# A change to a kernel

A Trainium2 kernel in Tile for eight cores. Each change is traced through the code before it is run; then its result is given, and at the end why.

## The inputs

From the reference program:

~~~python
D_MODEL = 2048
BATCH = 1
SEQ = 256
DEPTH = 2
MIX = D_MODEL
HALF = MIX // 2
HEAD_DIM = 128
N_HEADS = HALF // HEAD_DIM
POOL_WINDOWS = (2, 4, 8, 16)
POOL_GROUPS = len(POOL_WINDOWS)
POOL_GW = HALF // POOL_GROUPS
MOBA_BLOCK = 256
MOBA_TOPK = 3
MOBA_Q_CHUNK = 64
DSA_TOPK_MAX = 256
DSA_IDX_HEADS = 8
DSA_IDX_DIM = 64
DSA_Q_CHUNK = 128
CONV_WIDTH = 31
N_EVEN = (DEPTH + 1) // 2
N_ODD = DEPTH // 2
EVEN_WIDTHS = (HALF, HALF, HALF, HALF, MIX)
EVEN_IN = 4 * HALF + MIX
ODD_WIDTHS = (HALF, HALF, HALF, DSA_IDX_HEADS * DSA_IDX_DIM, DSA_IDX_HEADS, DSA_IDX_DIM, HALF, HALF, MIX)
ODD_IN = 5 * HALF + DSA_IDX_HEADS * DSA_IDX_DIM + DSA_IDX_HEADS + DSA_IDX_DIM + MIX
EPS = 1e-6
NEG_INF = -1e30
kernel_name = 'hybrid_pool_moba_dsa_conformer_trunk'
_drawn_inputs = setup_float32
def setup_float32(seed: int = 0) -> dict:
    key = jax.random.key(0)
    ks = jax.random.split(key, 18)
    f32 = jnp.float32
    def nrm(k, shape, s):
        return jax.random.normal(k, shape, f32) * s
    return {
        'x': nrm(ks[0], (BATCH, SEQ, D_MODEL), 1.0),
        'c': nrm(ks[1], (BATCH, D_MODEL), 1.0),
        'norm_g': 1.0 + nrm(ks[2], (DEPTH, D_MODEL), 0.02),
        'ada_w': nrm(ks[3], (DEPTH, D_MODEL, 3 * D_MODEL), 0.5 * D_MODEL ** -0.5),
        'ada_b': nrm(ks[4], (DEPTH, 3 * D_MODEL), 0.02),
        'w_out': nrm(ks[5], (DEPTH, MIX, D_MODEL), MIX ** -0.5),
        'ev_w_in': nrm(ks[6], (N_EVEN, D_MODEL, EVEN_IN), D_MODEL ** -0.5),
        'pool_w': nrm(ks[7], (N_EVEN, POOL_GROUPS, POOL_GW, POOL_GW), POOL_GW ** -0.5),
        'pool_scale': 1.0 + nrm(ks[8], (N_EVEN, HALF), 0.1),
        'moba_qn': 1.0 + nrm(ks[9], (N_EVEN, HEAD_DIM), 0.02),
        'moba_kn': 1.0 + nrm(ks[10], (N_EVEN, HEAD_DIM), 0.02),
        'od_w_in': nrm(ks[11], (N_ODD, D_MODEL, ODD_IN), D_MODEL ** -0.5),
        'dsa_qn': 1.0 + nrm(ks[12], (N_ODD, HEAD_DIM), 0.02),
        'dsa_kn': 1.0 + nrm(ks[13], (N_ODD, HEAD_DIM), 0.02),
        'conv_w': nrm(ks[14], (N_ODD, CONV_WIDTH, HALF), CONV_WIDTH ** -0.5),
        'conv_b': nrm(ks[15], (N_ODD, HALF), 0.02),
        'conv_ln_g': 1.0 + nrm(ks[16], (N_ODD, HALF), 0.02),
        'conv_ln_b': nrm(ks[17], (N_ODD, HALF), 0.02),
    }
def setup_float32(seed=0):
    import zlib
    import numpy as np
    out = dict(_drawn_inputs(seed))
    spreads = {}
    factors = {'norm_g': 5.089,
     'ada_b': 2.986,
     'pool_scale': 3.602,
     'moba_qn': 8.0,
     'moba_kn': 8.0,
     'dsa_qn': 8.0,
     'dsa_kn': 8.0,
     'conv_b': 8.0,
     'conv_ln_g': 8.0,
     'conv_ln_b': 8.0}
    for name, (base, spread) in spreads.items():
        noise = np.random.default_rng([zlib.crc32(name.encode()), seed]).standard_normal(out[name].shape)
        drawn = base * np.exp(spread * noise) if base else spread * noise
        out[name] = __import__('jax').numpy.asarray(drawn.astype(out[name].dtype))
    for name, factor in factors.items():
        out[name] = (out[name] * factor).astype(out[name].dtype)
    return out
def setup_inputs():
    return {k: jnp.asarray(v).astype(jnp.bfloat16) for k, v in setup_float32(0).items()}
~~~

## The kernel

This version passes the check below. Parts that the changes do not touch are left out, as marked.

~~~python
import math
import ml_dtypes
import numpy as np
import concourse.bass as bass
from concourse import mybir
RG = [list(range(8))]
F32 = mybir.dt.float32
F32R = mybir.dt.float32r
F16 = mybir.dt.float16
BF16 = mybir.dt.bfloat16
AF = mybir.ActivationFunctionType
ALU = mybir.AluOpType
AX = mybir.AxisListType
C8 = ("core_a", "core_b", "hbm")
NEG = -1e30
YS = 1.0 / 16.0
# ... lines 17 to 28 left out
def _tables():
    pos = np.arange(256)
    dist = (pos[:, None] - pos[None, :]).astype(np.float32)
    bias = np.zeros((8, 256, 256), np.float32)
    band = np.zeros((8, 256, 256), np.float32)
    for h in range(8):
        bias[h] = np.where(dist >= 0, -(2.0 ** -(h + 1)) * dist, NEG)
# ... lines 36 to 39 left out
    caus = np.where(dist >= 0, 0.0, NEG).astype(np.float32).reshape(8, 32, 256)
    return bias.astype(ml_dtypes.bfloat16), band.astype(np.float16), caus
def kernel(tc, ins, outs):
    nc = tc.nc
    bias_t, band_t, caus_t = _tables()
    bias_d = nc.inline_tensor(bias_t, name="tb_bias")
    band_d = nc.inline_tensor(band_t, name="tb_band")
    caus_d = nc.inline_tensor(caus_t, name="tb_caus")
# ... lines 48 to 50 left out
    delt = np.tile(np.eye(32, dtype=np.float32), (4, 1))
    esel_d = nc.inline_tensor(esel.reshape(8, 256), name="tb_esel")
    delt_d = nc.inline_tensor(delt, name="tb_delt")
    sp, aq, gq = nc.sync, nc.scalar, nc.gpsimd
    PE, ACT, DVE, SPE = mybir.EngineType.PE, mybir.EngineType.Activation, mybir.EngineType.DVE, mybir.EngineType.SP
    pid = sp.partition_id()
    pida = aq.partition_id()
    pidv = nc.vector.partition_id()
    act = aq.activation
    V = nc.vector
    G = nc.gpsimd
    mm = nc.tensor.matmul
    SYNC = mybir.DependencyInfo(mybir.DependencyClass.Sync, mybir.DependencyReason.DATA)
    with (
# ... lines 65 to 71 stand in the diff
        def P(name, shape=(128, 512), dt=F32, tag="z", bufs=7):
            return ps.tile(list(shape), dt, name=name, tag=tag, bufs=bufs)
        wlog = []
        def wdma(dst, src, after=None, depth=3):
            i = sp.dma_start(out=dst, in_=src)
            if len(wlog) >= depth:
                tc.add_manual_dep(i.ins, wlog[-depth].ins.name, SYNC, reason="pace")
# ... lines 79 to 84 stand in the diff
        x_n = [T([128, 2048], BF16, f"x_n{t}", tag=f"n{t}") for t in range(2)]
        for t in range(2):
            wdma(x_n[t][:], ins["x"][0, t * 128 : t * 128 + 128, :])
        nc.scalar.add_instruction(
            mybir.InstLoadActFuncSet(name=nc.get_next_instruction_name(), act_func_set_id=6, engine=ACT, ins=[], outs=[])
        )
        aq.dma_start(out=rows[16:20, :], in_=ins["norm_g"][:, :].rearrange("l (t p) -> (l t) p", p=128))
        abv = ins["ada_b"][:, :].rearrange("l (s n) -> (l s) n", s=3)
        for t in range(2):
            aq.dma_start(out=rows[20 + 6 * t : 26 + 6 * t, :], in_=abv[:, bass.ds(pida * 256 + t * 128, 128)])
        rows2 = T([128, 128], BF16, "rows2")
        V.memset(rows2[:], 0.0)
        for i, nm in enumerate(("pool_scale", "moba_qn", "moba_kn", "dsa_qn", "dsa_kn", "conv_b", "conv_ln_g", "conv_ln_b")):
            G.dma_start(out=rows2[32 + i : 33 + i, :], in_=ins[nm][:, :])
        G.dma_start(out=rows2[40:71, :], in_=ins["conv_w"][0])
        ada = {}
        def ada_load(l, s, after=None):
            ada[l, s] = sb.tile([128, 16, 256], BF16, name=f"ada{l}{s}", tag="ada", bufs=3)
            src = ins["ada_w"][l].rearrange("(k p) n -> p k n", p=128)[:, :, bass.ds(pid * 256 + s * 2048, 256)]
            for h in range(2):
                wdma(ada[l, s][:, h * 8 : h * 8 + 8, :], src[:, h * 8 : h * 8 + 8, :], after)
        ada_load(0, 1)
        ada_load(0, 0)
        ev = ins["ev_w_in"][0].rearrange("(k p) n -> p k n", p=128)
        od = ins["od_w_in"][0].rearrange("(k p) n -> p k n", p=128)
        wqk = T([128, 2, 16, 128], BF16, "wqk", tag="s8c")
        wu = T([128, 16, 256], BF16, "wu")
        wv = T([128, 16, 128], BF16, "wv", tag="s4b")
        wg = T([128, 2, 16, 128], BF16, "wg", tag="s8e")
        def ld(dst, src, off, n, after=None, halves=(0, 1)):
            for h in halves:
                wdma(dst[:, h * 8 : h * 8 + 8, :], src[:, h * 8 : h * 8 + 8, bass.ds(pid * n + off, n)], after)
# ... lines 117 to 134 stand in the diff
        V.memset(ones[:], 1.0)
        ones_r = T([128, 128], F32R, "ones_r")
# ... lines 137 to 143 stand in the diff
        V.memset(lnxs[:], -math.log(XS))
        lnxm = T([128, 1], F32, "lnxm")
        V.memset(lnxm[:], math.log(XS))
        one_c = T([128, 1], F32, "one_c")
        V.memset(one_c[:], 1.0)
        def sigmoid_of(dst, xc):
            act(dst, xc, AF.Exp, scale=-1.0)
            act(dst, dst, AF.Ln, bias=one_c[0 : dst.shape[0], :])
            act(dst, dst, AF.Exp, scale=-1.0)
        vp = P("vp", (128, 128), BF16)
        nc.tensor.transpose(vp[:], rows[:], ident_b[:])
        vec = T([128, 32], F32, "vec")
        V.tensor_copy(vec[:], vp[:, 0:32])
        cac = T([128, 16], F32, "cac")
        V.tensor_scalar(cac[:], vec[:, 0:16], -40.0, None, ALU.max)
        ca = T([128, 16], F32, "ca")
        sigmoid_of(ca[:], cac[:])
        V.tensor_tensor(ca[:], ca[:], cac[:], ALU.mult)
        cah = T([128, 16, 2], BF16, "cah")
        V.tensor_copy(cah[:, :, 0], ca[:])
        V.tensor_tensor(cah[:, :, 1], ca[:], cah[:, :, 0], ALU.subtract)
        mod = T([128, 2, 3, 2], F32, "mod")
        def ada_vec(l, s):
            pm = P(f"pm{l}{s}", (128, 2, 2), tag="pm", bufs=1)
            for t in range(2):
                for k in range(16):
                    mm(pm[:, t, :], ada[l, s][:, k, t * 128 : t * 128 + 128], cah[:, k, :], start=k == 0, stop=k == 15)
            V.tensor_reduce(mod[:, l, s, :], pm[:], AX.X, ALU.add)
            for t in range(2):
                o = 20 + 6 * t + l * 3 + s
                V.tensor_tensor(mod[:, l, s, t : t + 1], mod[:, l, s, t : t + 1], vec[:, o : o + 1], ALU.add)
        def mk_a(dst, l):
            V.tensor_scalar(dst, mod[:, l, 1, :], 1.0, None, ALU.add)
            V.tensor_tensor(dst, dst, vec[:, 16 + 2 * l : 18 + 2 * l], ALU.mult)
        ssq = T([128, 2], F32, "ssq")
        junk = T([128, 2048], BF16, "junk", tag="s4")
        junk2 = T([128, 2048], BF16, "junk2", tag="sl")
        act(junk[:], x_n[0][:], AF.Square, accum_out=ssq[:, 0:1])
        V.scalar_tensor_tensor(junk2[:], x_n[1][:], 1.0, x_n[1][:], ALU.mult, ALU.mult, accum_out=ssq[:, 1:2])
        rst = T([128, 2], F32, "rst")
        act(rst[:], ssq[:], AF.Ln, scale=1.0 / 2048, bias=eps[:])
        act(rst[:], rst[:], AF.Exp, scale=-0.5)
        def bcast_row(dst_ps, col2):
            for t in range(2):
                dg = wk.tile([128, 128], F32, name="dg", tag="dg")
# ... lines 189 to 194 stand in the diff
                for t in range(2):
# ... lines 196 to 208 stand in the diff
                if rearrange:
                    inc = cc.remote_dma_broadcast_einops(dst, src, remote_sem=recv, rearrange=pattern)
                else:
                    inc = cc.remote_dma_broadcast_einops(dst, src, remote_sem=recv, repeat=pattern)
                cc.wait_inc(recv, inc, acquire=[dst])
        ada_vec(0, 1)
# ... lines 215 to 253 stand in the diff
        V.tensor_copy(vec2[:], vp2[:])
        qs = T([128, 4], F32, "qs")
        V.tensor_copy(qs[:], vec2[:, 33:37])
        V.tensor_scalar(qs[:, 0:1], vec2[:, 33:34], 128.0 ** -0.5, None, ALU.mult)
        V.tensor_scalar(qs[:, 2:3], vec2[:, 35:36], 128.0 ** -0.5, None, ALU.mult)
# ... lines 259 to 274 stand in the diff
        def qknorm(dst, src, scale_col, nm, extra=None):
            sq = wk.tile([128, 256], F32R, name="sq" + nm, tag="sq")
            act(sq[:], src, AF.Square)
            sp_ = P("ssp" + nm)
            mm(sp_[:, 0:256], ones_r[:], sq[:], start=True, stop=True)
            r = wk.tile([128, 256], F32, name="r" + nm, tag="qr")
            act(r[:], sp_[:, 0:256], AF.Ln, scale=1.0 / 128, bias=eps[:])
            act(r[:], r[:], AF.Exp, scale=-0.5)
            V.scalar_tensor_tensor(dst, src, scale_col, r[:], ALU.mult, ALU.mult)
        class Att:
            def __init__(self, nm, qT, kT):
                self.nm, self.qT, self.kT = nm, qT, kT
                self.pT = T([128, 2, 256], F16, "pT" + nm, tag="pT")
                self.s, self.p = [], []
            def scores(self, last=True):
                for t in range(2):
                    n = 128 * (t + 1)
                    s = P(f"s{self.nm}{t}")
                    mm(s[:, 0:n], self.qT[:, t * 128 : t * 128 + 128], self.kT[:, 0:n], start=True, stop=False)
                    mm(s[:, 0:n], ident_b[:], bias_s[:, t, 0:n], start=False, stop=last)
                    self.s.append(s)
            def mask(self, m):
                for t in range(2):
                    n = 128 * (t + 1)
                    for rr in range(4):
                        mm(self.s[t][:, 0:n], idw[:, 96 - 32 * rr : 224 - 32 * rr], m[:, 4 * t + rr, 0:n], start=False, stop=rr == 3)
            def softmax(self):
                for t in range(2):
                    n = 128 * (t + 1)
                    s = self.s[t]
                    st = wk.tile([128, 4], F32, name=f"st{self.nm}{t}", tag="st")
                    V.tensor_reduce(st[:, 0:1], s[:, 0:n], AX.X, ALU.max, negate=True)
                    p = wk.tile([128, 256], F16, name=f"p{self.nm}{t}", tag="p")
                    act(p[:, 0:n], s[:, 0:n], AF.Exp, bias=st[:, 0:1], accum_out=st[:, 1:2])
                    V.reciprocal(st[:, 2:3], st[:, 1:2])
                    V.tensor_scalar(p[:, 0:n], p[:, 0:n], st[:, 2:3], None, ALU.mult)
                    self.p.append(p)
            def transp(self):
                for t in range(2):
                    pp = P(f"pp{self.nm}{t}", (128, 2, 128), F16)
                    for u in range(t + 1):
                        nc.tensor.transpose(pp[:, u, :], self.p[t][:, u * 128 : u * 128 + 128], ident_h[:])
                    V.tensor_copy(self.pT[:, 0 : t + 1, t * 128 : t * 128 + 128], pp[:, 0 : t + 1, :])
            def out(self, v):
                o = P("o" + self.nm)
                for t in range(2):
                    for u in range(t + 1):
                        mm(o[:, t * 128 : t * 128 + 128], v[:, u, :], self.pT[:, u, t * 128 : t * 128 + 128], start=u == 0, stop=u == t)
                return o
        zg = P("zg")
        gmm(zg, 0, wg[:, 0])
        qT0 = T([128, 256], F32R, "qT0", tag="tA")
        kT0 = T([128, 256], F32R, "kT0", tag="tB")
        qknorm(qT0[:], zq[:, 0:256], qs[:, 0:1], "q0")
        qknorm(kT0[:], zk[:, 0:256], qs[:, 1:2], "k0")
        gmm(zg, 256, wg[:, 1])
        a0 = Att("a0", qT0, kT0)
        a0.scores()
        a0.softmax()
        gc0 = T([128, 512], F32, "gc0", tag="gc")
# ... lines 335 to 341 stand in the diff
            for k in range(16):
                mm(zu[:, t * 256 : t * 256 + 256], hh[:, k, t * 128 : t * 128 + 128], wu[:, k, :], start=k == 0, stop=k == 15)
        V.tensor_copy(us[:].rearrange("p a b -> p (a b)"), zu[:])
        a0.transp()
        zv = P("zv")
        vs = T([128, 2, 128], F16, "vs")
        for t in range(2):
            if t == 1:
                dT = T([128, 2, 256], F16, "dT", tag="tC")
                dp = P("dp")
                for c in range(2):
                    mm(dp[:, c * 256 : c * 256 + 256], us[:, 0, c * 128 : c * 128 + 128], band_s[:, 0, :], start=True, stop=False)
                    mm(dp[:, c * 256 : c * 256 + 256], us[:, 1, c * 128 : c * 128 + 128], band_s[:, 1, :], start=False, stop=True)
                V.tensor_copy(dT[:].rearrange("p a b -> p (a b)"), dp[:])
            for k in range(16):
                mm(zv[:, t * 128 : t * 128 + 128], hh[:, k, t * 128 : t * 128 + 128], wv[:, k, :], start=k == 0, stop=k == 15)
        nc.scalar.copy(vs[:].rearrange("p a b -> p (a b)"), zv[:, 0:256])
        yp = P("yp")
        for c in range(2):
# ... lines 361 to 374 stand in the diff
            for t in range(2):
                nc.tensor.transpose(xop[:, f, t * 128 : t * 128 + 128], xo_n[:, t, f * 128 : f * 128 + 128], ident_b[:])
        nc.scalar.copy(xoT[:], xop[:])
        ada_vec(0, 2)
        gate0 = T([128, 2], F32, "gate0")
        V.tensor_scalar(gate0[:], mod[:, 0, 2, :], 1.0 / YS, None, ALU.mult)
        ada_vec(1, 1)
        A1 = T([128, 2], F32, "A1")
        mk_a(A1[:], 1)
        V.tensor_scalar(A1[:], A1[:], XS, None, ALU.mult)
        xos = [P("xo0"), P("xo1")]
# ... lines 386 to 432 stand in the diff
        act(lnv[:], stp[:, 0:256], AF.Ln, scale=1.0 / 2048, bias=eps[:])
        sd1 = T([128, 256], F32, "sd1")
        act(sd1[:], lnv[:], AF.Exp, scale=0.5, bias=lnxm[:])
        rs1 = T([128, 256], F32, "rs1")
# ... lines 437 to 443 stand in the diff
        V.scalar_tensor_tensor(qi[:], sd1[64:128, :], bpi[64:128, :], zi[64:128, 0:256], ALU.mult, ALU.add)
        qg = T([64, 8, 32], F32, "qg")
        allgather(qg[:], qi[:].rearrange("p (s f) -> p s f", s=8), "R p S f -> S p R f", rearrange=True, stream="m")
        ki = T([64, 256], F32, "ki")
        V.scalar_tensor_tensor(ki[:], sd1[0:64, :], bpi[0:64, :], zi[0:64, 0:256], ALU.mult, ALU.add)
        V.tensor_tensor(ki[:], ki[:], rs1[0:64, :], ALU.mult)
        xow = T([128, 2, 2, 8, 34], F16, "xow")
# ... lines 451 to 457 stand in the diff
                mm(wp[0:8, 0:34], wix[:, 2 * r + f, 0:8], xow[:, 0, f, r, :], start=(f, r) == (0, 0), stop=False)
        for f in range(2):
            for r in range(8):
                mm(wp[0:8, 0:32], wix[:, 2 * r + f, 0:8], xow[:, 1, f, r, 0:32], start=False, stop=(f, r) == (1, 7))
        bpw = T([8, 1], F32, "bpw")
        V.tensor_reduce(bpw[:], wp[0:8, 32:34], AX.X, ALU.add)
# ... lines 464 to 499 stand in the diff
        src = score
        for i in range(8):
            m8 = wk.tile([32, 8], F32, name=f"m8{i}", tag="m8")
            V.max(m8[:], src[:])
            V.match_replace(work[:], m8[:], src[:], -3.0e38)
            src = work
        mskb = T([32, 256], BF16, "mskb")
# ... lines 507 to 591 stand in the diff
        nc.scalar.copy(gb1[:], gp[:, 0:256])
        x1n = T([128, 2, 256], F32, "x1n", tag="xoT")
        xnp = P("xnp", (128, 2, 256))
        for t in range(2):
            for f in range(2):
                nc.tensor.transpose(xnp[:, t, f * 128 : f * 128 + 128], x1[:, f, t * 128 : t * 128 + 128], ident[:])
        V.tensor_copy(x1n[:], xnp[:])
        xf = [P("xf0"), P("xf1")]
        for t in range(2):
            for r in range(8):
                mm(xf[t][:, 0:256], yg1[1][:, r, t * 128 : t * 128 + 128], wo[1][:, 8 + r, :], start=r == 0, stop=False)
        ov = outs[0][0].rearrange("(t p) (r n) -> p t r n", p=128, n=256)
        for t in range(2):
            for r in range(8):
                mm(xf[t][:, 0:256], yg1[0][:, r, t * 128 : t * 128 + 128], wo[1][:, r, :], start=False, stop=r == 7)
            tt = wk.tile([128, 256], F32, name="tt", tag="zt")
# ... lines 608 to 613 stand in the diff
~~~

## The check

Each version is built for the chip and then run in the instruction-level simulator with its race detector on. The run must end, and the outputs must be finite and agree with the reference within bounds. A version can fail by a data race, a semaphore race, a deadlock, NaN or inf, wrong values, a read of memory that it has not written, or a refusal by the build. The simulator fills memory that was never written with NaN and refuses most reads of bytes that still belong to an earlier tile. Tile gives a tile its slot at its first write; tiles of one tag take their slots in the order in which the code first writes them, while other ready work may be reordered; a deadlock over slots is found when the kernel is built. The race detector takes semaphore waits and drains, with what follows from them, as order. Queue order serves between TensorE's matmuls and transposes, except in the row-tile case below; on another engine it does not order a compute instruction's write after an earlier compute instruction's read, whatever the distance. It also counts as data races, when nothing orders them, two engines on one PSUM bank and 32-partition quadrant, reads included; two matmuls from different row tiles of one tiling mode into one bank and quadrant; and two Pool instructions in which different Q7 cores both read or both write the same 16 partitions, the cores being counted from each operand's start partition. A wait on an engine's compute instruction covers its earlier compute instructions. Most reads of SBUF or PSUM bytes last written under another tensor's name are refused, padding included.

## Change 1, to the kernel above

~~~diff
--- before.py
+++ after.py
@@ -65,7 +65,7 @@
         tc.tile_pool(name="sb", bufs=1) as sb,
         tc.tile_pool(name="wk", bufs=2) as wk,
         tc.tile_pool(name="ps", bufs=1, space=bass.MemoryType.PSUM) as ps,
-        tc.manual_schedule(engines={PE, SPE}),
+        tc.manual_schedule(engines={PE, SPE, ACT}),
     ):
         def T(shape, dt, name, **k):
             return sb.tile(shape, dt, name=name, **k)
@@ -79,6 +79,11 @@
             if after is not None:
                 tc.add_manual_dep(i.ins, after.ins.name, SYNC, reason="hold")
             wlog.append(i)
+        ident = T([128, 128], F32, "ident")
+        G.memset(ident[:], 1.0)
+        G.affine_select(out=ident[:], in_=ident[:], pattern=[[-1, 128]], compare_op=ALU.is_equal, fill=0.0, base=0, channel_multiplier=1)
+        ident_b = T([128, 128], BF16, "ident_b")
+        V.tensor_copy(ident_b[:], ident[:])
         rows = T([128, 128], BF16, "rows")
         V.memset(rows[:], 0.0)
         aq.dma_start(out=rows[0:16, :], in_=ins["c"][0].rearrange("(k p) -> k p", p=128))
@@ -117,18 +122,12 @@
         ld(wqk[:, 0], ev, 1024, 128, halves=(0,))
         ld(wqk[:, 1], ev, 2048, 128, halves=(0,))
         xo_n = T([128, 2, 256], BF16, "xo_n")
-        aq.dma_start(out=xo_n[:], in_=ins["x"][0].rearrange("(t p) d -> p t d", p=128)[:, :, bass.ds(pida * 256, 256)])
         bias_s = T([128, 2, 256], BF16, "bias_s")
         band_s = T([128, 2, 256], F16, "band_s")
         pw = T([128, 2, 128], BF16, "pw")
         caus_s = T([32, 256], F32, "caus_s")
         esel_s = T([8, 256], F32, "esel_s")
         delt_s = T([128, 32], F32, "delt_s")
-        ident = T([128, 128], F32, "ident")
-        G.memset(ident[:], 1.0)
-        G.affine_select(out=ident[:], in_=ident[:], pattern=[[-1, 128]], compare_op=ALU.is_equal, fill=0.0, base=0, channel_multiplier=1)
-        ident_b = T([128, 128], BF16, "ident_b")
-        V.tensor_copy(ident_b[:], ident[:])
         ident_h = T([128, 128], F16, "ident_h")
         V.tensor_copy(ident_h[:], ident[:])
         ones = T([128, 128], F32, "ones")
@@ -137,7 +136,7 @@
         V.tensor_copy(ones_r[:], ones[:])
         idw = T([32, 224], BF16, "idw")
         V.memset(idw[:], 0.0)
-        V.tensor_copy(idw[:, 96:128], ident[0:32, 0:32])
+        V.tensor_scalar(idw[:, 96:128], ident[0:32, 0:32], NEG, None, ALU.mult)
         eps = T([128, 1], F32, "eps")
         V.memset(eps[:], 1e-6)
         lnxs = T([128, 1], F32, "lnxs")
@@ -189,6 +188,7 @@
                 V.tensor_scalar(dg[:], ident[:], col2[:, t : t + 1], None, ALU.mult)
                 mm(dst_ps[:, t * 128 : t * 128 + 128], ones[:], dg[:], start=True, stop=True)
         xps = []
+        rp = P("rp")
         for g in range(4):
             xp = P(f"xp{g}", (128, 4, 256), BF16)
             for j in range(4):
@@ -196,13 +196,10 @@
                     k = g * 4 + j
                     nc.tensor.transpose(xp[:, j, t * 128 : t * 128 + 128], x_n[t][:, k * 128 : k * 128 + 128], ident_b[:])
             xps.append(xp)
-        rp = P("rp")
-        bcast_row(rp[:, 0:256], rst)
+            if g == 1:
+                bcast_row(rp[:, 0:256], rst)
         rb = T([128, 256], F32, "rb")
         V.tensor_copy(rb[:], rp[:, 0:256])
-        xh = [T([128, 4, 256], F32, f"xh{g}", tag=f"h{g}") for g in range(4)]
-        for g in range(4):
-            V.tensor_tensor(xh[g][:], xps[g][:], rb[:].unsqueeze(1).broadcast_to([128, 4, 256]), ALU.mult)
         def allgather(dst, src, pattern, stream=None, rearrange=None):
             with tc.collective(replica_groups=RG, shared_outs=[dst], sems=1, stream=stream) as cc:
                 (recv,) = cc.sems
@@ -215,39 +212,42 @@
         ada_vec(0, 0)
         mpay = T([128, 4], F32, "mpay")
         mk_a(mpay[:, 0:2], 0)
-        V.tensor_copy(mpay[:, 2:4], mod[:, 0, 0, :])
+        mp = V.tensor_copy(mpay[:, 2:4], mod[:, 0, 0, :])
         mg = T([128, 8, 4], F32, "mg")
         allgather(mg[:], mpay[:], "R p f -> S p R f", stream="m")
+        xh2 = T([128, 8, 256], F32, "xh2", tag="h23")
+        xh = [T([128, 4, 256], F32, f"xh{g}", tag=f"h{g}") for g in range(2)] + [xh2[:, 0:4, :], xh2[:, 4:8, :]]
+        for g in range(4):
+            for i in range(2):
+                V.tensor_tensor(xh[g][:, 2 * i : 2 * i + 2, :], xps[g][:, 2 * i : 2 * i + 2, :], rb[:].unsqueeze(1).broadcast_to([128, 2, 256]), ALU.mult)
+        ld(wqk[:, 0], ev, 1024, 128, halves=(1,))
+        ld(wqk[:, 1], ev, 2048, 128, halves=(1,), after=mp)
+        ld(wg[:, 0], ev, 4096, 128)
+        ld(wg[:, 1], ev, 5120, 128)
+        sp.dma_start(out=bias_s[:], in_=bias_d[bass.ds(pid, 1)].rearrange("o (t p) s -> p (o t) s", p=128))
+        for h in range(2):
+            wdma(wu[:, h * 8 : h * 8 + 8, :], ev[:, h * 8 : h * 8 + 8, bass.ds((pid // 2) * 256, 256)])
+        sp.dma_start(out=band_s[:], in_=band_d[bass.ds(pid, 1)].rearrange("o (t p) s -> p (o t) s", p=128))
+        ld(wv, ev, 3072, 128)
+        sp.dma_start(out=pw[:], in_=ins["pool_w"][0, 0].rearrange("(k p) n -> p k n", p=128))
+        sp.dma_start(out=xo_n[:], in_=ins["x"][0].rearrange("(t p) d -> p t d", p=128)[:, :, bass.ds(pid * 256, 256)])
+        sp.dma_start(out=caus_s[:], in_=caus_d[bass.ds(pid, 1)].rearrange("o q s -> q (o s)"))
+        sp.dma_start(out=esel_s[:], in_=esel_d[:, :])
+        sp.dma_start(out=delt_s[:], in_=delt_d[:, :])
         hh = T([128, 16, 256], F16, "hh", tag="s8b")
         hl = T([128, 16, 256], F16, "hl", tag="s8d")
         zq = P("zq")
         zk = P("zk")
-        H0 = None
         for k in range(16):
             A = mg[:, k // 2, k % 2 : k % 2 + 1]
             B = mg[:, k // 2, 2 + k % 2 : 3 + k % 2]
-            h0 = act(hh[:, k, :], xh[k // 4][:, k % 4, :], AF.Identity, scale=A, bias=B)
+            act(hh[:, k, :], xh[k // 4][:, k % 4, :], AF.Identity, scale=A, bias=B)
             t32 = wk.tile([128, 256], F32, name="t32", tag="t32", bufs=3)
             V.tensor_scalar(t32[:], xh[k // 4][:, k % 4, :], A, B, ALU.mult, ALU.add)
             (G if k % 2 else V).tensor_tensor(hl[:, k, :], t32[:], hh[:, k, :], ALU.subtract)
-            if k == 0:
-                H0 = h0
-                ld(wqk[:, 0], ev, 1024, 128, halves=(1,), after=H0)
-                ld(wqk[:, 1], ev, 2048, 128, halves=(1,))
-                ld(wg[:, 0], ev, 4096, 128)
-                ld(wg[:, 1], ev, 5120, 128)
-                for h in range(2):
-                    wdma(wu[:, h * 8 : h * 8 + 8, :], ev[:, h * 8 : h * 8 + 8, bass.ds((pid // 2) * 256, 256)])
-                ld(wv, ev, 3072, 128)
             for i, z in enumerate((zq, zk)):
                 mm(z[:, 0:256], wqk[:, i, k, :], hh[:, k, :], start=k == 0, stop=False)
                 mm(z[:, 0:256], wqk[:, i, k, :], hl[:, k, :], start=False, stop=k == 15)
-        aq.dma_start(out=bias_s[:], in_=bias_d[bass.ds(pida, 1)].rearrange("o (t p) s -> p (o t) s", p=128))
-        aq.dma_start(out=band_s[:], in_=band_d[bass.ds(pida, 1)].rearrange("o (t p) s -> p (o t) s", p=128))
-        aq.dma_start(out=pw[:], in_=ins["pool_w"][0, 0].rearrange("(k p) n -> p k n", p=128))
-        aq.dma_start(out=caus_s[:], in_=caus_d[bass.ds(pida, 1)].rearrange("o q s -> q (o s)"))
-        aq.dma_start(out=esel_s[:], in_=esel_d[:, :])
-        aq.dma_start(out=delt_s[:], in_=delt_d[:, :])
         vp2 = P("vp2", (128, 128), BF16)
         nc.tensor.transpose(vp2[:], rows2[:], ident_b[:])
         vec2 = T([128, 128], F32, "vec2")
@@ -259,16 +259,15 @@
         pscale = T([128, 1], F32, "pscale")
         V.tensor_scalar(pscale[:], vec2[:, 32:33], YS, None, ALU.mult)
         wo = [T([128, 16, 256], BF16, "wo0"), None]
-        def wo_load(l):
+        def wo_load(l, halves=(0, 1), after=None):
             if l:
                 wo[1] = T([128, 16, 256], BF16, "wo1", tag="s8e")
             src = ins["w_out"][l].rearrange("(k p) n -> p k n", p=128)
-            for h in range(2):
-                wdma(wo[l][:, h * 8 : h * 8 + 8, :], src[:, h * 8 : h * 8 + 8, :])
+            for h in halves:
+                wdma(wo[l][:, h * 8 : h * 8 + 8, :], src[:, h * 8 : h * 8 + 8, :], after)
         ada_load(0, 2)
         ada_load(1, 1)
-        wo_load(0)
-        ada_load(1, 0)
+        wo_load(0, (0,))
         def gmm(z, col, w):
             for k in range(16):
                 mm(z[:, col : col + 256], w[:, k, :], hh[:, k, :], start=k == 0, stop=k == 15)
@@ -335,7 +334,7 @@
         V.tensor_scalar(gc0[:], zg[:], -40.0, None, ALU.max)
         sg0 = T([128, 512], F32, "sg0", tag="sg")
         sigmoid_of(sg0[:], gc0[:])
-        G.tensor_tensor(sg0[:], sg0[:], gc0[:], ALU.mult)
+        V.tensor_tensor(sg0[:], sg0[:], gc0[:], ALU.mult)
         us = T([128, 2, 256], F16, "us", tag="tD")
         zu = P("zu")
         for t in range(2):
@@ -361,14 +360,12 @@
             mm(yp[:, 0:256], pw[:, c, :], dT[:, c, :], start=c == 0, stop=c == 1)
         ypay0 = [T([128, 256], F16, f"ypay0{j}") for j in range(2)]
         yg0 = [T([128, 8, 256], F16, f"yg0{j}", tag=f"n{j}") for j in range(2)]
-        V.scalar_tensor_tensor(ypay0[0][:], yp[:, 0:256], pscale[:], sg0[:, 0:256], ALU.mult, ALU.mult)
+        y00 = V.scalar_tensor_tensor(ypay0[0][:], yp[:, 0:256], pscale[:], sg0[:, 0:256], ALU.mult, ALU.mult)
         allgather(yg0[0][:], ypay0[0][:], "R p f -> S p R f", stream="p")
         o0 = a0.out(vs)
-        V.scalar_tensor_tensor(ypay0[1][:], o0[:, 0:256], YS, sg0[:, 256:512], ALU.mult, ALU.mult)
+        wo_load(0, (1,), after=y00)
+        y01 = V.scalar_tensor_tensor(ypay0[1][:], o0[:, 0:256], YS, sg0[:, 256:512], ALU.mult, ALU.mult)
         allgather(yg0[1][:], ypay0[1][:], "R p f -> S p R f", stream="q")
-        diag = T([128, 31, 128], BF16, "diag", tag="s8c")
-        for j in range(31):
-            G.tensor_scalar(diag[:, j, :], ident[:], vec2[:, 40 + j : 41 + j], None, ALU.mult)
         xoT = T([128, 2, 256], F32, "xoT", tag="xoT")
         xop = P("xop", (128, 2, 256), BF16)
         for f in range(2):
@@ -386,47 +383,52 @@
         for f in range(2):
             for r in range(8):
                 mm(xos[f][:, 0:256], wo[0][:, r, f * 128 : f * 128 + 128], yg0[0][:, r, :], start=r == 0, stop=False)
-        ada_vec(1, 0)
+        diag = T([128, 31, 128], BF16, "diag", tag="s8c")
+        for j in range(31):
+            di = G.tensor_scalar(diag[:, j, :], ident[:], vec2[:, 40 + j : 41 + j], None, ALU.mult)
+            if j == 0:
+                tc.add_manual_dep(di.ins, y01.ins.name, SYNC, reason="later")
         wix = T([128, 16, 136], BF16, "wix")
         wz = T([128, 5, 16, 128], BF16, "wz", tag="s20")
         wzg = T([128, 2, 16, 128], BF16, "wzg", tag="s8d")
-        wdma(wix[:, :, 0:72], od[:, :, 3584:3656])
+        wdma(wix[:, :, 0:72], od[:, :, 3584:3656], y01)
         wdma(wix[:, :, 72:136], od[:, :, bass.ds(pid * 64 + 3072, 64)])
         x1 = T([128, 2, 256], F32, "x1")
         sq1 = T([128, 2, 256], F32R, "sq1", tag="sl")
-        xhi = [T([128, 258], F16, f"xhi{f}") for f in range(2)]
-        xlo = [T([128, 256], F16, f"xlo{f}") for f in range(2)]
+        xhi = [T([128, 256], F16, f"xhi{f}") for f in range(2)]
+        xlo = T([128, 2, 258], F16, "xlo")
         xgh = [T([128, 8, 258], F16, f"xgh{f}", tag=f"h{f}") for f in range(2)]
-        xgl = [T([128, 8, 256], F16, f"xgl{f}", tag=f"h{2 + f}") for f in range(2)]
+        xgl = T([128, 8, 2, 258], F16, "xgl", tag="h23")
         sqp = P("sqp")
         for f in range(2):
             for r in range(8):
                 mm(xos[f][:, 0:256], wo[0][:, 8 + r, f * 128 : f * 128 + 128], yg0[1][:, r, :], start=False, stop=r == 7)
             V.scalar_tensor_tensor(x1[:, f, :], xos[f][:, 0:256], gate0[:, f : f + 1], xoT[:, f, :], ALU.mult, ALU.add)
-            act(xhi[f][:, 0:256], x1[:, f, :], AF.Copy, scale=A1[:, f : f + 1])
-            V.tensor_copy(xhi[f][:, 256:257], mod[:, 1, 0, f : f + 1])
-            V.tensor_tensor(xhi[f][:, 257:258], mod[:, 1, 0, f : f + 1], xhi[f][:, 256:257], ALU.subtract)
-            allgather(xgh[f][:], xhi[f][:], "R p f -> S p R f", stream=f"xh{f}")
+            xi = act(xhi[f][:], x1[:, f, :], AF.Copy, scale=A1[:, f : f + 1])
+            allgather(xgh[f][:, :, 0:256], xhi[f][:], "R p f -> S p R f", stream=f"xh{f}")
             act(sq1[:, f, :], x1[:, f, :], AF.Square)
-            V.scalar_tensor_tensor(xlo[f][:], x1[:, f, :], A1[:, f : f + 1], xhi[f][:, 0:256], ALU.mult, ALU.subtract)
+            V.scalar_tensor_tensor(xlo[:, f, 0:256], x1[:, f, :], A1[:, f : f + 1], xhi[f][:], ALU.mult, ALU.subtract)
+        ada_load(1, 0, after=xi)
         for f in range(2):
             mm(sqp[0:1, 0:256], ones_r[:, 0:1], sq1[:, f, :], start=f == 0, stop=f == 1)
         sqr = T([1, 256], F32, "sqr")
-        V.tensor_copy(sqr[:], sqp[0:1, 0:256])
+        nc.scalar.copy(sqr[:], sqp[0:1, 0:256])
         sqg = T([8, 256], F32, "sqg")
         allgather(sqg[:], sqr[:], "R p f -> S (R p) f", stream="m")
-        for f in range(2):
-            allgather(xgl[f][:], xlo[f][:], "R p f -> S p R f", stream=f"xl{f}")
+        zi = P("zi")
+        for f in range(2):
+            for r in range(8):
+                mm(zi[:, 0:256], wix[:, 2 * r + f, 8:136], xgh[f][:, r, 0:256], start=(f, r) == (0, 0), stop=False)
+        ada_vec(1, 0)
+        V.tensor_copy(xlo[:, :, 256], mod[:, 1, 0, :])
+        xl = V.tensor_tensor(xlo[:, :, 257], mod[:, 1, 0, :], xlo[:, :, 256], ALU.subtract)
+        allgather(xgl[:].rearrange("p r a b -> p r (a b)"), xlo[:].rearrange("p a b -> p (a b)"), "R p f -> S p R f", stream="xl")
         ZO = {"q": 0, "k": 1024, "v": 2048, "ga": 3656, "gb": 4680, "g0": 5704, "g1": 6728}
         ZI = {"gb": 0, "ga": 1, "q": 2, "k": 3, "v": 4, "g0": 5, "g1": 6}
-        for nm in ("gb", "ga", "q", "k", "v", "g0", "g1"):
-            ld(wz[:, ZI[nm]] if ZI[nm] < 5 else wzg[:, ZI[nm] - 5], od, ZO[nm], 128)
+        for nm in ("gb", "ga", "q", "k", "g1", "g0", "v"):
+            ld(wz[:, ZI[nm]] if ZI[nm] < 5 else wzg[:, ZI[nm] - 5], od, ZO[nm], 128, after=xl)
         ada_load(1, 2)
         wo_load(1)
-        zi = P("zi")
-        for f in range(2):
-            for r in range(8):
-                mm(zi[:, 0:258], wix[:, 2 * r + f, 8:136], xgh[f][:, r, :], start=(f, r) == (0, 0), stop=False)
         stp = P("stp")
         mm(stp[:, 0:256], ones[0:8, :], sqg[:], start=True, stop=True)
         lnv = T([128, 256], F32, "lnv")
@@ -437,7 +439,12 @@
         act(rs1[:], lnv[:], AF.Exp, scale=-0.5, bias=lnxs[:])
         for f in range(2):
             for r in range(8):
-                mm(zi[:, 0:256], wix[:, 2 * r + f, 8:136], xgl[f][:, r, :], start=False, stop=(f, r) == (1, 7))
+                mm(zi[:, 256:258], wix[:, 2 * r + f, 8:136], xgl[:, r, f, 256:258], start=(f, r) == (0, 0), stop=(f, r) == (1, 7))
+        for f in range(2):
+            for r in range(8):
+                mm(zi[:, 0:256], wix[:, 2 * r + f, 8:136], xgl[:, r, f, 0:256], start=False, stop=(f, r) == (1, 7))
+        for f in range(2):
+            V.tensor_copy(xgh[f][:, :, 256:258], xgl[:, :, f, 256:258])
         bpi = T([128, 1], F32, "bpi")
         V.tensor_reduce(bpi[:], zi[:, 256:258], AX.X, ALU.add)
         qi = T([64, 256], F32, "qi")
@@ -451,7 +458,7 @@
         for f in range(2):
             V.tensor_copy(xow[:, 0, f, :, 0:32], xgh[f][:, :, bass.ds(pidv * 32, 32)])
             V.tensor_copy(xow[:, 0, f, :, 32:34], xgh[f][:, :, 256:258])
-            V.tensor_copy(xow[:, 1, f, :, 0:32], xgl[f][:, :, bass.ds(pidv * 32, 32)])
+            V.tensor_copy(xow[:, 1, f, :, 0:32], xgl[:, :, f, bass.ds(pidv * 32, 32)])
         wp = P("wp")
         for f in range(2):
             for r in range(8):
@@ -464,36 +471,58 @@
         wi_own = T([8, 32], F32, "wi_own")
         V.scalar_tensor_tensor(wi_own[:], sd1[0:8, bass.ds(pidv * 32, 32)], bpw[:], wp[0:8, 0:32], ALU.mult, ALU.add)
         wsel = T([128, 2, 32], F32, "wsel")
-        def z1(dst, nm, rs=True):
-            w = wz[:, ZI[nm]] if ZI[nm] < 5 else wzg[:, ZI[nm] - 5]
-            z = P("z1" + nm)
-            for f in range(2):
+        class Z1:
+            def __init__(self, nm):
+                self.nm = nm
+                self.w = wz[:, ZI[nm]] if ZI[nm] < 5 else wzg[:, ZI[nm] - 5]
+                self.z = P("z1" + nm)
+            def half(self, f):
                 for r in range(8):
-                    mm(z[:, 0:258], w[:, 2 * r + f, :], xgh[f][:, r, :], start=(f, r) == (0, 0), stop=(f, r) == (1, 7))
-            bp = wk.tile([128, 1], F32, name="bp" + nm, tag="bp")
-            V.tensor_reduce(bp[:], z[:, 256:258], AX.X, ALU.add)
-            if not rs:
-                V.scalar_tensor_tensor(dst, sd1[:], bp[:], z[:, 0:256], ALU.mult, ALU.add)
-                return
-            zt = wk.tile([128, 256], F32, name="zt" + nm, tag="zt")
-            V.scalar_tensor_tensor(zt[:], sd1[:], bp[:], z[:, 0:256], ALU.mult, ALU.add)
-            G.tensor_tensor(dst, zt[:], rs1[:], ALU.mult)
-        gb = T([128, 256], F32, "gb")
-        z1(gb[:], "gb")
+                    mm(self.z[:, 0:258], self.w[:, 2 * r + f, :], xgh[f][:, r, :], start=(f, r) == (0, 0), stop=(f, r) == (1, 7))
+                return self
+            def evac(self, dst, rs=None):
+                nm, z = self.nm, self.z
+                bp = wk.tile([128, 1], F32, name="bp" + nm, tag="bp")
+                V.tensor_reduce(bp[:], z[:, 256:258], AX.X, ALU.add)
+                if rs is None:
+                    V.scalar_tensor_tensor(dst, sd1[:], bp[:], z[:, 0:256], ALU.mult, ALU.add)
+                    return
+                zt = wk.tile([128, 256], F32, name="zt" + nm, tag="zt")
+                V.scalar_tensor_tensor(zt[:], sd1[:], bp[:], z[:, 0:256], ALU.mult, ALU.add)
+                rs.tensor_tensor(dst, zt[:], rs1[:], ALU.mult)
+        sd2 = T([1, 256], F32R, "sd2")
+        V.scalar_tensor_tensor(sd2[:], sd1[0:1, :], 128e-6, sd1[0:1, :], ALU.mult, ALU.mult)
+        class QK1:
+            def __init__(self, src, nm):
+                self.src, self.nm = src, nm
+                self.sq = wk.tile([128, 256], F32R, name="sq" + nm, tag="sq")
+                act(self.sq[:], src, AF.Square)
+            def ssum(self):
+                self.p = P("ssp" + self.nm)
+                mm(self.p[:, 0:256], ones_r[:], self.sq[:], start=True, stop=False)
+                mm(self.p[:, 0:256], ones_r[0:1, :], sd2[:], start=False, stop=True)
+            def fin(self, dst, col):
+                r = wk.tile([128, 256], F32, name="r" + self.nm, tag="qr")
+                act(r[:], self.p[:, 0:256], AF.Ln, scale=1.0 / 128)
+                act(r[:], r[:], AF.Exp, scale=-0.5)
+                V.scalar_tensor_tensor(dst, self.src, col, r[:], ALU.mult, ALU.mult)
+        zgb = Z1("gb").half(0).half(1)
         wp2 = P("wp2")
         for a in range(2):
             mm(wp2[:, a * 32 : a * 32 + 32], esel_s[:, a * 128 : a * 128 + 128], wi_own[:], start=True, stop=True)
-            V.tensor_tensor(wsel[:, a, :], wp2[:, a * 32 : a * 32 + 32], delt_s[:], ALU.mult)
         lg = T([128, 2, 256], F32, "lg", tag="sl")
+        lps = []
         for a in range(2):
             lp = P(f"lp{a}")
             mm(lp[:, 0:256], qg[:, a * 4 : a * 4 + 4, :].rearrange("p a b -> p (a b)"), ki[:], start=True, stop=True)
             act(lg[:, a, :], lp[:, 0:256], AF.Relu)
-        ga = T([128, 256], F32, "ga")
-        z1(ga[:], "ga")
+        for a in range(2):
+            V.tensor_tensor(wsel[:, a, :], wp2[:, a * 32 : a * 32 + 32], delt_s[:], ALU.mult)
+        zga = Z1("ga").half(0)
         scp = P("scp")
         for a in range(2):
             mm(scp[0:32, 0:256], wsel[:, a, :], lg[:, a, :], start=a == 0, stop=a == 1)
+        zga.half(1)
         score = T([32, 256], F32, "score")
         V.tensor_tensor(score[:], scp[0:32, 0:256], caus_s[:], ALU.add)
         work = T([32, 256], F32, "work")
@@ -507,85 +536,98 @@
         V.tensor_tensor(mskb[:], work[:], score[:], ALU.is_equal)
         mkg = T([32, 8, 256], BF16, "mkg", tag="s4")
         allgather(mkg[:], mskb[:], "R p f -> S p R f", stream="m")
+        gb = T([128, 256], F32, "gb")
+        ga = T([128, 256], F32, "ga")
+        zgb.evac(gb[:], V)
         gbc = T([128, 256], F32, "gbc", tag="tC")
-        G.tensor_scalar(gbc[:], gb[:], -40.0, None, ALU.max)
+        V.tensor_scalar(gbc[:], gb[:], -40.0, None, ALU.max)
+        zga.evac(ga[:], V)
         eg = T([128, 256], F32, "eg", tag="tD")
         sigmoid_of(eg[:], gbc[:])
         up = T([128, 286], F16, "up")
         V.memset(up[:, 0:30], 0.0)
-        G.tensor_tensor(up[:, 30:286], ga[:], eg[:], ALU.mult)
+        V.tensor_tensor(up[:, 30:286], ga[:], eg[:], ALU.mult)
         qz = T([128, 256], F32, "qz", tag="tA")
         kz = T([128, 256], F32, "kz", tag="tB")
-        z1(qz[:], "q")
+        Z1("q").half(0).half(1).evac(qz[:])
+        nq = QK1(qz[:], "q1")
         cp = P("cp")
         for j in range(31):
             mm(cp[:, 0:256], diag[:, j, :], up[:, j : j + 256], start=j == 0, stop=j == 30)
         cvf = T([128, 256], F32, "cvf")
-        act(cvf[:], cp[:, 0:256], AF.Identity, bias=vec2[:, 37:38])
         cv = T([128, 512], F32R, "cv")
         act(cv[:, 0:256], cp[:, 0:256], AF.Identity, bias=vec2[:, 37:38])
-        act(cv[:, 256:512], cvf[:], AF.Square)
-        z1(kz[:], "k")
+        act(cv[:, 256:512], cp[:, 0:256], AF.Square, bias=vec2[:, 37:38])
+        act(cvf[:], cp[:, 0:256], AF.Identity, bias=vec2[:, 37:38])
+        zk1 = Z1("k").half(0)
+        nq.ssum()
         clp = P("clp")
         mm(clp[0:1, :], ones_r[:, 0:1], cv[:], start=True, stop=True)
+        zk1.half(1).evac(kz[:])
         clr = T([1, 512], F32, "clr")
         nc.scalar.copy(clr[:], clp[0:1, :])
         clg = T([8, 512], F32, "clg")
         allgather(clg[:], clr[:], "R p f -> S (R p) f", stream="c")
         qT1 = T([128, 256], F32R, "qT1")
         kT1 = T([128, 256], F32R, "kT1")
-        qknorm(qT1[:], qz[:], qs[:, 2:3], "q1")
-        qknorm(kT1[:], kz[:], qs[:, 3:4], "k1")
-        vT = T([128, 256], F16, "vT")
-        z1(vT[:], "v")
-        gz = T([128, 512], F32, "gz", tag="gc")
-        z1(gz[:, 256:512], "g1")
+        nq.fin(qT1[:], qs[:, 2:3])
+        nk = QK1(kz[:], "k1")
+        zg1 = Z1("g1").half(0)
+        nk.ssum()
+        zg1.half(1)
+        nk.fin(kT1[:], qs[:, 3:4])
+        gzc = T([128, 2, 256], F32, "gzc")
+        sg1 = T([128, 2, 256], F32, "sg1", tag="sg")
+        def gate(z, j):
+            gz = wk.tile([128, 256], F32, name=f"gz{j}", tag="gz")
+            z.evac(gz[:], V)
+            V.tensor_scalar(gzc[:, j, :], gz[:], -40.0, None, ALU.max)
+            sigmoid_of(sg1[:, j, :], gzc[:, j, :])
+            V.scalar_tensor_tensor(sg1[:, j, :], sg1[:, j, :], YS, gzc[:, j, :], ALU.mult, ALU.mult)
+        gate(zg1, 1)
         ctp = P("ctp")
         mm(ctp[:], ones[0:8, :], clg[:], start=True, stop=True)
         mu = T([128, 256], F32, "mu")
         act(mu[:], ctp[:, 0:256], AF.Copy, scale=1.0 / 1024)
         va = T([128, 256], F32, "va")
-        G.tensor_tensor(va[:], mu[:], mu[:], ALU.mult)
+        V.tensor_tensor(va[:], mu[:], mu[:], ALU.mult)
         V.scalar_tensor_tensor(va[:], ctp[:, 256:512], 1.0 / 1024, va[:], ALU.mult, ALU.subtract)
-        G.tensor_scalar(va[:], va[:], 0.0, None, ALU.max)
+        V.tensor_scalar(va[:], va[:], 0.0, None, ALU.max)
+        yn = T([128, 256], F32, "yn")
+        V.tensor_tensor(yn[:], cvf[:], mu[:], ALU.subtract)
         act(va[:], va[:], AF.Ln, bias=eps[:])
         act(va[:], va[:], AF.Exp, scale=-0.5)
-        yn = T([128, 256], F32, "yn")
-        G.tensor_tensor(yn[:], cvf[:], mu[:], ALU.subtract)
-        G.tensor_tensor(yn[:], yn[:], va[:], ALU.mult)
-        G.tensor_scalar(yn[:], yn[:], vec2[:, 38:39], vec2[:, 39:40], ALU.mult, ALU.add)
-        G.tensor_scalar(yn[:], yn[:], -40.0, None, ALU.max)
+        V.tensor_tensor(yn[:], yn[:], va[:], ALU.mult)
+        V.tensor_scalar(yn[:], yn[:], vec2[:, 38:39], vec2[:, 39:40], ALU.mult, ALU.add)
+        V.tensor_scalar(yn[:], yn[:], -40.0, None, ALU.max)
         yc = T([128, 256], F32, "yc")
         sigmoid_of(yc[:], yn[:])
+        V.tensor_tensor(yc[:], yc[:], yn[:], ALU.mult)
+        a1 = Att("a1", qT1, kT1)
+        a1.scores(last=False)
+        zg0 = Z1("g0").half(0).half(1)
+        ypay1 = [T([128, 256], F16, f"ypay1{j}") for j in range(2)]
+        yg1 = [T([128, 8, 256], F16, f"yg1{j}", tag=f"n{j}") for j in range(2)]
+        V.tensor_tensor(ypay1[1][:], yc[:], sg1[:, 1, :], ALU.mult)
+        allgather(yg1[1][:], ypay1[1][:], "R p f -> S p R f", stream="p")
+        a1.mask(mkg)
+        a1.softmax()
+        gate(zg0, 0)
+        vT = T([128, 256], F16, "vT")
+        zv1 = Z1("v").half(0).half(1)
+        zv1.evac(vT[:], V)
+        a1.transp()
         vnp = P("vnp", (128, 2, 128), F16)
         for t in range(2):
             nc.tensor.transpose(vnp[:, t, :], vT[:, t * 128 : t * 128 + 128], ident_h[:])
         vn = T([128, 2, 128], F16, "vn")
         nc.scalar.copy(vn[:], vnp[:])
-        a1 = Att("a1", qT1, kT1)
-        a1.scores(last=False)
-        z1(gz[:, 0:256], "g0")
-        gzc = T([128, 512], F32, "gzc")
-        G.tensor_scalar(gzc[:], gz[:], -40.0, None, ALU.max)
-        sg1 = T([128, 512], F32, "sg1", tag="sg")
-        sigmoid_of(sg1[:], gzc[:])
-        G.tensor_tensor(sg1[:], sg1[:], gzc[:], ALU.mult)
-        G.tensor_tensor(yc[:], yc[:], yn[:], ALU.mult)
-        ypay1 = [T([128, 256], F16, f"ypay1{j}") for j in range(2)]
-        yg1 = [T([128, 8, 256], F16, f"yg1{j}", tag=f"n{j}") for j in range(2)]
-        V.scalar_tensor_tensor(ypay1[1][:], yc[:], YS, sg1[:, 256:512], ALU.mult, ALU.mult)
-        allgather(yg1[1][:], ypay1[1][:], "R p f -> S p R f", stream="p")
-        mkn = T([32, 8, 256], BF16, "mkn", tag="s4b")
-        V.tensor_scalar(mkn[:], mkg[:], NEG, None, ALU.mult)
-        a1.mask(mkn)
-        a1.softmax()
+        o1 = a1.out(vn)
+        V.tensor_tensor(ypay1[0][:], o1[:, 0:256], sg1[:, 0, :], ALU.mult)
+        allgather(yg1[0][:], ypay1[0][:], "R p f -> S p R f", stream="q")
         ada_vec(1, 2)
         gate1 = T([128, 2], F32, "gate1")
         V.tensor_scalar(gate1[:], mod[:, 1, 2, :], 1.0 / YS, None, ALU.mult)
-        a1.transp()
-        o1 = a1.out(vn)
-        V.scalar_tensor_tensor(ypay1[0][:], o1[:, 0:256], YS, sg1[:, 0:256], ALU.mult, ALU.mult)
-        allgather(yg1[0][:], ypay1[0][:], "R p f -> S p R f", stream="q")
         gp = P("gp")
         bcast_row(gp[:, 0:256], gate1)
         gb1 = T([128, 256], F32, "gb1")
@@ -608,6 +650,6 @@
             V.tensor_tensor(tt[:], xf[t][:, 0:256], gb1[:], ALU.mult)
             opay = T([128, 256], BF16, f"opay{t}")
             V.tensor_tensor(opay[:], tt[:], x1n[:, t, :], ALU.add)
-            og = T([128, 8, 256], BF16, f"og{t}", tag=f"h{2 + t}")
+            og = T([128, 8, 256], BF16, f"og{t}", tag=f"h{t}")
             allgather(og[:], opay[:], "R p f -> S p R f", stream=f"o{t}")
             sp.dma_start(out=ov[:, t], in_=og[:])
~~~

### Trace

1. The diff, hunk by hunk:
- ACT joins the manual schedule.
- `ident`/`ident_b` move up; the `xo_n`, `bias_s`, `band_s`, `pw`, `caus_s`, `esel_s`, `delt_s` loads move from `aq` to `sp`; `idw` now carries NEG.
- `rp` is first written inside the `xp` loop.
- `xh` becomes h0, h1 and an 8 KiB `xh2` under tag `h23`; loads are held by `mp`.
- `wo_load` is split and `y00`/`y01` gate loads; `diag` moves later.
- `xhi` shrinks to 256 columns; `xlo`/`xgl` merge to 258 columns and now carry the bias columns.
- `zi` is summed in three passes instead of two.
- `xow` reads the merged `xgl`.
- `Z1`, `QK1`, `sd2` replace `z1` and part of `qknorm`.
- The tail is reordered, `mkg` feeds `mask` directly, and `og` takes tags h0/h1.

2. Identity and `idw`. `ident` is written by Pool, `ident_b` by VectorE, both before `vp`. `idw[:, 96:128]` becomes NEG on its diagonal and -0 elsewhere. `mask` multiplies it by `mkg`, whose values are 0 or 1, so a masked key gets about -1e30, the product that `mkn` gave before. Values agree.

3. PSUM slots at the front. Tag `z` has 7 slots. First writes run vp, xp0, xp1, rp, xp2, xp3, then pm under its own tag, zq, zk. `zk` takes vp's slot, which `vec` has freed. Does `rp` hold PE up before `rst`? The two acts that make `rst` depend on `ssq`, which depends on `x_n`, and on nothing later on PE, so PE waits and proceeds. No cycle there.

4. `h23`. `xh2` is [128,8,256] F32, 8192 bytes; `xgl` is [128,8,2,258] F16, 8256 bytes; the slot takes the larger. `xh[2]` and `xh[3]` are slices of `xh2`, and the `k // 4` indexing still selects them: k=0 reads xh0, k=9 reads `xh2[:, 1]`, k=15 reads `xh2[:, 7]`. The hh acts and t32 ops are its only readers and precede the gather. Closed.

5. SP order. `ada` has 3 buffers: (0,1), (0,0), (0,2), then (1,1) on the first slot, (1,0) on the second, (1,2) on the third. Each displaced tile was read by an `ada_vec` that needs nothing later on SP: (0,2) is read before (1,2) loads. Do `after=y00`, `y01`, `xi`, `xl` form a ring? `y00` needs pw, wu, band and wg, queued earlier; `y01` needs wv, also earlier; `xi` needs both halves of `wo0`, and `xo_n`, queued earlier; `xl` needs ada (1,0), queued before the wz loads, which are held on `xl`. No ring is visible.

6. ACT order. The sqr copy follows the two Square acts. `lnv`, `sd1`, `rs1` follow and wait for `sqg`. PE issues `ada_vec(1, 0)` before `stp`; neither needs a later act. In the tail, `eg` needs `zgb`, and `z1cp` work needs `up`; `qz`'s Square follows. `gate(zg1, 1)` follows `nk.fin`. `softmax` waits on the mask gather, which no later act feeds. PSUM reuse there needs readers issued earlier. Closed as far as the printed lines reach.

7. `sd2`. `qz` now stays multiplied by `sd1`, so the mean square carries `sd1` squared; the K=1 matmul adds 128e-6 times `sd1` squared, and Ln with 1/128 yields (mean square + eps) in the scaled unit. Every partition of `sd1` holds the same row, because `stp` uses an all-ones stationary operand. The second matmul uses start=False on the same columns as the first. Sound.

8. Bias columns. `xlo[:, :, 256]` and `[..., 257]` are written by VectorE from `mod` before the gather. `xgh[f][:, :, 256:258]` is written locally by `V.tensor_copy` from `xgl` before `xow` and `Z1.half` read it. Every byte read is written under its own name.

9. `zi` by hand. M is 128 (`wix[..., 8:136]`), so all four quadrants are written. The tile is [128,512] F32, one 2 KiB bank.
- Pass 1, trip (0,0): `mm(zi[:, 0:256], ..., xgh[0][:, 0, 0:256], start=True, stop=False)` clears the bank's bits, writes columns 0 to 255 and sets their bits. Trips to (1,7) add. Columns 0 to 255 hold the high-part sum H.
- Pass 2: `mm(zi[:, 256:258], ..., start=(f, r) == (0, 0), ...)`. On (0,0) start is True again.
Does that start touch columns 0 to 255? The Trainium skill's PSUM page states that a first matmul clears bits over the whole 2 KiB bank on the quadrants written, whichever bytes it writes; the data stays. So the bits of columns 0 to 255 become clear while H remains. Trips (0,1) to (1,7) set bits only for 256 and 257.
- Pass 3, trip (0,0): `mm(zi[:, 0:256], ..., xgl[:, 0, 0, 0:256], start=False, ...)`. The bits are clear, so it overwrites H. Trips to (1,7) add onto that. The end value is L alone, the f16 residual sum.

10. Can another order save H? PE is in the manual schedule, so the three passes issue as written, and the skill states that matmuls complete in program order. The earlier version used one group over 0:258 and then added the low part without a second start, so it had no second clear. `zg`, `dp`, `zu`, `zv` and `pm` also start twice in a bank, but each earlier column range is finished and never added to again.

11. Consequence. `qi` and `ki` are `sd1 * bpi + zi[:, 0:256]`, now with only rounding residue plus the per-feature bias. `lg`, `score`, the eight `max`/`match_replace` rounds (64 keys) and `mskb` follow from nearly token-independent values. For queries beyond 64 keys the kept set is unrelated to the right one. `a1.mask` puts -1e30 on the wrong keys, and `ypay1[0]` feeds half of `xf`. The values stay finite: every causal row keeps some key. The weights `wi_own` come from `wp`, which is a single group (one start) and is right, but that does not restore the keys.

12. Remaining places. `og` on h0/h1 waits for `xgh`'s readers, which end with `Z1("v")`. `cv`'s Square takes the bias from `vec2[:, 37:38]` on the same `cp`, equal to squaring `cvf`. `diag` reuses s8c after `wqk`'s matmuls.

13. Weighing. No race, ring or unwritten read shows in the printed lines. The second start in `zi`'s bank is certain on every schedule, so the forecast is a run that ends with finite but wrong outputs. The remaining doubt is whether the DSA half's share of the output stays within the bounds.

Verdict before the run: it gives wrong values (chance of passing: 8 in 100).

### Result

The version was refused by the build.

~~~text
ValueError: Not enough space for pool "wk" with 13.1875 kb per partition, max_allocated=0 in MemoryType.SB. There was 12.375 kb per partition left
Pool allocated at kernel.py:77
~~~

## Trying a fix

The message says that pool `wk` asks 13.1875 kb per partition with 12.375 left beside `sb`: 832 bytes too many. Recounted: `dg` 2 x 512, `t32` 3 x 1024, `sq`, `qr`, `zt` and `gz` 2 x 1024 each, `p` 2 x 512, and `st`, `m8`, `bp` 2 x 32 each give 13504 bytes, exactly 13.1875 kb. The line `gz = wk.tile(...)` in `gate` added a tag of 2048 bytes. At least 832 must go. Tag `t32` has slots of the same size, and its last readers are the `hl` subtractions, long before `gate`, so `gz` can live there without competing with `zt`. The refusal hid the fault of step 9: `start` on `zi[:, 256:258]` clears the bits of H. Those columns need no start, since pass 1 already cleared the bank.

~~~diff
--- before.py
+++ after.py
@@ -440,5 +440,5 @@
         for f in range(2):
             for r in range(8):
-                mm(zi[:, 256:258], wix[:, 2 * r + f, 8:136], xgl[:, r, f, 256:258], start=(f, r) == (0, 0), stop=(f, r) == (1, 7))
+                mm(zi[:, 256:258], wix[:, 2 * r + f, 8:136], xgl[:, r, f, 256:258], start=False, stop=False)
         for f in range(2):
             for r in range(8):
@@ -580,5 +580,5 @@
         sg1 = T([128, 2, 256], F32, "sg1", tag="sg")
         def gate(z, j):
-            gz = wk.tile([128, 256], F32, name=f"gz{j}", tag="gz")
+            gz = wk.tile([128, 256], F32, name=f"gz{j}", tag="t32", bufs=3)
             z.evac(gz[:], V)
             V.tensor_scalar(gzc[:, j, :], gz[:], -40.0, None, ALU.max)
~~~

`wk` falls by 2048 bytes to 11456, or 11.1875 kb, and fits in 12.375. `gz1` and `gz0` wait only for `t32` readers that need nothing from the tail, so no ring over slots arises. In `zi`, the first matmul on columns 256:258 finds clear bits and overwrites, and the low part then adds onto H. Remaining risk is a fault that the refusal hid, such as an ACT order or a race in the rearranged tail; none shows in the printed lines. Chance of passing: 77 in 100.

The patched version passed the check.

The run confirms that the pools fit and that no check objects to the kernel with both hunks; it was not run on a chip. The `gz` hunk cures the shortage for the check and keeps `gate` whole. It gives up the tag of its own for `gz{j}` and adds only a wait on long-finished readers. The `zi` hunk mends step 9's second start, but no run had that start without the shortage, so its need is not proven by a run.

## Why change 1 failed

A pool must fit in what the earlier pools leave; the rule comes from the message. Before the change, `gz` was an `sb` tile on tag `gc`, whose slot `gc0` already paid for, so `wk` had no such tag. The room also shrank: `sd2`, `h23` and `xlo` add more to `sb` than the smaller `xhi` tiles give back, 1056 bytes net. It took both: with the earlier room of 13728 bytes a `wk` of 13504 would have fitted, and without the `gz` tag a `wk` of 11456 fits in the smaller room of 12672.

For `zi`, the Trainium skill's PSUM page gives the rule: a first matmul clears the bits of the whole bank on the quadrants written, and a later matmul without it overwrites where the bit is clear. One start for columns 0 to 257 protected the earlier version.

On a chip. The build refuses this version, so no program exists and nothing reaches a chip.

The trace in hindsight. No step added up SBUF space. Step 1 lists the tail as "reordered" and passes over `gz = wk.tile([128, 256], F32, name=f"gz{j}", tag="gz")`, a new tag in a pool with `bufs=2`. Step 4 sized `h23` but added nothing up, and `sd2` was checked in step 7 for its values only. That the kernel still fitted was assumed.

Steps 9 to 11 name a different fault, the second start in `zi`'s bank. No run reached it, because the build refused first; step 13's forecast of a run that ends was therefore false. By the PSUM page's rule on clearing bits over a bank the fault is likely real, and the patched version does not have it: its `zi[:, 256:258]` matmul has `start=False, stop=False`. Step 6 also speaks of "z1cp", a name that is not in the code.

To carry over. When a change adds a tag to a pool or makes the largest tile of a tag larger, multiply the padded bytes by `bufs` and add up all the pools that are open together against the SBUF limit.
